# A change to a kernel

A Trainium2 kernel in raw Bass. Each change is traced through the code before it is run; then its result is given, and at the end why.

## The inputs

From the reference program:

~~~python
D_MODEL = 1024
BATCH = 1
SEQ = 1024
DEPTH = 1
MLA_HEADS = 8
QK_NOPE = 64
QK_ROPE = 32
V_HEAD = 64
Q_LORA = 256
KV_LORA = 128
ROPE_THETA = 10000.0
Q_BLOCK = 128
MLA_WIDTH = MLA_HEADS * V_HEAD
RWKV_HEADS = 8
RWKV_HEAD = 64
RWKV_WIDTH = RWKV_HEADS * RWKV_HEAD
DECAY_LORA = 64
A_LORA = 64
GATE_LORA = 128
GN_EPS = 64e-5
N_BRANCHES = 2
MIX_WIDTH = MLA_WIDTH + RWKV_WIDTH
FFN_HIDDEN = 2816
CONV_WIDTH = 3
NORM_EPS = 1e-6
MLA_COLS = Q_LORA + KV_LORA + QK_ROPE
RWKV_COLS = 3 * RWKV_WIDTH + A_LORA + 2 * DECAY_LORA + 2 * GATE_LORA
GATE_COLS = N_BRANCHES * D_MODEL
IN_COLS = MLA_COLS + RWKV_COLS + GATE_COLS
GLA_HEADS = 4
GLA_DK = 64
GLA_DV = 128
GLA_QK_WIDTH = GLA_HEADS * GLA_DK
GLA_WIDTH = GLA_HEADS * GLA_DV
GATE_RANK = 16
GATE_NORMALIZER = 16.0
CHUNK = 64
CONV_WIDTH_2 = D_MODEL // 2
CONV_GROUPS = 8
CONV_K = 3
MIX_WIDTH_2 = GLA_WIDTH + CONV_WIDTH_2
D_FF = int(math.ceil(8 * D_MODEL / 3 / 256) * 256)
COL_Q = GLA_QK_WIDTH
COL_K = GLA_QK_WIDTH
def setup_inputs(seed=0):
    out = dict(first_inputs(seed))
    for name, value in second_inputs(seed + 1).items():
        if name != "x":
            out[name + "_2"] = value
    return out
def setup_inputs(seed=0):
    import zlib
    import numpy as np
    out = dict(_drawn_inputs(seed))
    spreads = {}
    factors = {'q_a_norm_g': 8.0,
     'kv_a_norm_g': 8.0,
     'qn_norm_g': 8.0,
     'qr_norm_g': 8.0,
     'kn_norm_g': 8.0,
     'kr_norm_g': 8.0,
     'w2': 57.617,
     'ln_x_b': 14.53,
     'ffn_conv_b': 4.086,
     'b_gate_2': 8.0,
     'gla_norm_g_2': 24.45,
     'norm2_g_2': 5.06,
     'norm_f_g_2': 8.028,
     'a0': 6.959,
     'k_k': 5.621,
     'k_a': 5.123,
     'ln_x_g': 5.934,
     'norm_ffn_g': 2.739}
    for name, (base, spread) in spreads.items():
        noise = np.random.default_rng([zlib.crc32(name.encode()), seed]).standard_normal(out[name].shape)
        drawn = base * np.exp(spread * noise) if base else spread * noise
        out[name] = __import__('jax').numpy.asarray(drawn.astype(out[name].dtype))
    for name, factor in factors.items():
        out[name] = (out[name] * factor).astype(out[name].dtype)
    return out
~~~

## The kernel

This version passes the check below. Parts that the changes do not touch are left out, as marked.

~~~python
from contextlib import ExitStack
import math
import numpy as np
import concourse.bass as bass
from concourse import mybir
F32 = mybir.dt.float32
FR = mybir.dt.float32r
I32 = mybir.dt.int32
ACT = mybir.ActivationFunctionType
ALU = mybir.AluOpType
AX = mybir.AxisListType
P = 128
# ... lines 13 to 54 left out
        self.sems, self.value, self.frees, self.place, self.before, self.ends = {}, {}, {}, {}, {}, {}
# ... lines 56 to 65 left out
    def at(self, name, *key):
        if self.counting:
            return None, 1
        name, key = self.same.get((name, key), (name, key))
        return self.sems[name], self.value[name, key]
# ... lines 71 to 75 left out
    def dma(self, name, *key):
        return self.mark(name, key, 16)
# ... lines 78 to 98 left out
    def wait_ge(self, sem, value):
        if sem is not None and self.seen.get(id(sem), 0) < value:
            self.seen[id(sem)] = value
            self.e.wait_ge(sem, value)
    def sig(self, name, *key, frees=None):
        self.now = (name, key)
        if frees is not None and self.plan.counting:
            self.plan.frees.setdefault(frees, []).append(self.now)
        return self.plan.mark(name, key, 1)
# ... lines 108 to 168 left out
def program(nc, a, out):
    ctx = ExitStack()
    with ctx:
        plan = Plan(nc, ctx)
        at, end, dma = plan.at, plan.end, plan.dma
# ... lines 174 to 187 left out
        HT, AR, EX = [region(room, n, w) for n, w in (("HT", 8192), ("AR", 22528), ("EX", 4096))]
        room.close()
        HH, HL = [region(ctx, n, 8192, FR) for n in ("HH", "HL")]
# ... lines 191 to 210 left out
        ps = ctx.enter_context(nc.psum_tensor("ps", [P, 8, 512], F32))
# ... lines 212 to 227 left out
        HT3, HH3, HL3 = v3(HT, 8), v3(HH, 8), v3(HL, 8)
# ... lines 229 to 263 left out
        def mm(pe, o, l, r, start, stop, lax=False):
            if lax:
                return pe.e.matmul(o, l, r, start=start, stop=stop, skip_group_check=True)
            return pe.e.matmul(o, l, r, start=start, stop=stop)
        def tr(pe, o, i):
            return pe.e.transpose(o, i, ident)
        def cp(e, o, x):
            return e.e.activation(o, x, ACT.Copy)
        def tt(e, o, x, y, op):
            return e.e.tensor_tensor(o, x, y, op)
# ... lines 274 to 283 left out
        def first_loads(sp):
            for t in range(NT):
# ... lines 286 to 289 left out
                if t == 1:
                    for i in range(2):
                        g = slice(4 * i, 4 * i + 4)
# ... lines 293 to 316 left out
        def project(pe, t):
            b = take(pe, "mc", t)
            o, ts_ = ps[:, b, 0:416], slice(t * P, (t + 1) * P)
# ... lines 320 to 331 left out
        def norm1_ve(ve):
# ... lines 333 to 344 left out
            for t in range(NT):
# ... lines 346 to 351 left out
                for h in range(2):
                    hi, lo = [z[:, 4 * h:4 * h + 4, t * P:(t + 1) * P] for z in (HH3, HL3)]
                    ve.wait_ge(*at("ae_norm1", "hi", t, h))
                    tt(ve, lo, v3(NT1[h], 4), hi.bitcast(F32), ALU.subtract).then_inc(*ve.sig("ve_norm1", "lo", t, h))
                if t == 0:
                    for i in range(2):
                        g = slice(4 * i, 4 * i + 4)
                        ve.wait_ge(*at("ae_norm1", "wm", i))
                        tt(ve, WML3[:, g, :], WM3[:, g, :], WMH3[:, g, :].bitcast(F32),
                           ALU.subtract).then_inc(*ve.sig("ve_norm1", "wm", i))
# ... lines 362 to 364 left out
        def norm1_ae(ae):
            ae.wait_ge(*at("ve_norm1", "one"))
            ae.e.activation(sm(8, 1), sm(8, 1), ACT.Sqrt).then_inc(*ae.sig("ae_norm1", "table"))
            def high(t):
                for h in range(2):
                    ae.wait_ge(*at("ve_norm1", "ht", t, h))
                    cp(ae, HH3[:, 4 * h:4 * h + 4, t * P:(t + 1) * P], v3(NT1[h], 4)).then_inc(*ae.sig("ae_norm1", "hi", t, h))
            def weights(i):
                g = slice(4 * i, 4 * i + 4)
                ae.wait_ge(*at(f"dma_wm{i}", 0))
                cp(ae, WMH3[:, g, :], WM3[:, g, :]).then_inc(*ae.sig("ae_norm1", "wm", i))
# ... lines 376 to 397 left out
        def projected(ae, t):
            ae.wait_ge(*at("pe_mla", "mc", t))
            cp(ae, MC3[:, t, :], ps[:, bank("mc", t), 0:416]).then_inc(*ae.sig("ae_mla", "mc", t, frees=("mc", t)))
# ... lines 401 to 406 left out
        def first_hi(ae, s):
# ... lines 408 to 410 left out
            cp(ae, HI[s % 2], wtile(*FIRST[s])).then_inc(*ae.sig("ae_first", s))
        def first_lo(ge, s):
            ge.wait_ge(*at("ae_first", s))
            tt(ge, wrest(*FIRST[s]), wtile(*FIRST[s]), HI[s % 2].bitcast(F32), ALU.subtract).then_inc(*ge.sig("ge_first", s))
# ... lines 415 to 500 left out
        def rotate(ve, name, a4, b4, q):
# ... lines 502 to 512 left out
            tt(ve, a4, w[0], w[1], ALU.subtract).then_inc(*ve.sig("ve_mla", name, "a"))
# ... lines 514 to 602 left out
        def mla_ae(ae):
# ... lines 604 to 611 left out
            for t in range(NT):
                for hh in range(2):
                    ae.wait_ge(*at("pe_mla", "q", t, hh))
                    cp(ae, Q3[:, t, hh * 384:(hh + 1) * 384], ps[:, bank("q", t, hh), 0:384]).then_inc(
# ... lines 616 to 627 left out
            for h in range(8):
                if h == 1:
                    gates_ae(ae, 17, 18)
                for n, dst in enumerate((HQT[h % 3], HKT[h % 3])):
# ... lines 632 to 634 left out
                    cp(ae, dst[:, 512:1024], ps[0:96, bank("hT", h, n, 1), :]).then_inc(
                        *ae.sig("ae_mla", "hT", h, n, frees=("hT", h, n, 1)))
            ae.close("mla", "ae")
        def mla_ge(ge):
# ... lines 639 to 642 left out
            for h in range(8):
                ge.e.dma_start(a["v_d"][h].rearrange("p (t n) -> p t n", t=8), KV4[:, :, h, 64:128]).then_inc(
# ... lines 645 to 656 left out
        def mla_sp(sp):
# ... lines 658 to 660 left out
            for h in range(8):
                for n, src in enumerate((HQT[h % 3], HKT[h % 3])):
                    sp.wait_ge(*at("ve_mla", "hT", h, n))
                    sp.wait_ge(*at("ae_mla", "hT", h, n))
                    sp.e.dma_start(a["qk_d"][h, n], src).then_inc(*dma(f"dma_qk{h % 3}", h, n))
# ... lines 666 to 698 left out
        def shift_ae(ae):
            mla_over(ae)
            for ft in range(16):
# ... lines 702 to 704 left out
                for h in range(2):
                    ae.wait_ge(*at("pe_rw", "proj", ft, h))
                    cp(ae, RAW[s][0:n, 1 + 512 * h:513 + 512 * h], ps[0:n, bank("rw", ft, h), :]).then_inc(
# ... lines 708 to 713 left out
                if 1 <= ft < 13:
                    for g in range(2):
# ... lines 716 to 722 left out
                        cp(ae, u, v3(ps[:, bank("uT", ft - 1, g), :], 4)).then_inc(
# ... lines 724 to 762 left out
        def shift_ge(ge):
            for ft in range(16):
                first_lo(ge, 11 + ft)
                if 9 <= ft < 13:
                    cols_ = slice((ft - 9) * P, (ft - 8) * P)
# ... lines 768 to 790 left out
        def prep_pe(pe):
            pe.wait_ge(*at("dma_rows", "all"))
            def lora(t):
                sl = slice(t * P, (t + 1) * P)
# ... lines 795 to 819 left out
                    ae.e.activation(WB[t % 2][j], WB[t % 2][j], ACT.Sigmoid).then_inc(*ae.sig("ae_rw", "sig", t, nm))
                gates_ae(ae, *(GATES_AT[t - 1] if t else (18, 20)))
            ae.wait_ge(*at("ve_rw", "gg", 1, 7))
            ae.e.activation(GG, GG, ACT.Exp, scale=-EH).then_inc(*ae.sig("ae_rw", "gg"))
            ae.close("prep", "ae")
            gates_ae(ae, *GATES_AT[NT - 1])
        def prep_ve(ve):
            ve.wait_ge(*at("ae_rw", "ul", 15))
            ve.wait_ge(*at("pe_rw", "proj", 15, 1))
            ve.wait_ge(*at("dma_rows", "all"))
            ve.wait_ge(*at("ve_rw", "u", 15))
            ve.wait_ge(*at("ae_rw", "rn"))
            ts(ve, RN, RN, 1e-12, None, ALU.max, None).then_inc(*ve.sig("ve_rw", "rnmax"))
            ve.wait_ge(*at("ve_rw", "rnmax"))
            ve.e.reciprocal(RN, RN).then_inc(*ve.sig("ve_rw", "rninv"))
            ve.wait_ge(*at("ve_rw", "rninv"))
            ts(ve, RN, RN, -1.0, None, ALU.mult, None).then_inc(*ve.sig("ve_rw", "rnneg"))
            ve.wait_ge(*at("ve_rw", "rnneg"))
            for t in range(NT):
                aa, k2, kkn, bb, sgf, sgb, tm = WB[t % 2]
                if t >= 2:
                    ve.wait_ge(*at(f"dma_st{t % 2}", t - 2))
                    ve.wait_ge(*at("ve_rw", "bonus", t - 2))
                    ve.wait_ge(*at("pe_rw", "ct", t - 2))
                for nm, _, _, _, bias, j in LORA:
                    ve.wait_ge(*at("pe_rw", "lora", t, nm))
                    tt(ve, WB[t % 2][j], ps[:, bank("lora", t, nm), :], bias,
                       ALU.add).then_inc(*ve.sig("ve_rw", "lora", t, nm, frees=("lora", t, nm)))
                r_, k_ = UR[:, t, :], UK[:, t, :]
                tt(ve, kkn, k_, KKB, ALU.mult).then_inc(*ve.sig("ve_rw", "kkn0", t))
                ve.wait_ge(*at("ve_rw", "kkn0", t))
                tt(ve, v3(kkn, 8), v3(kkn, 8), bl(RN3[:, t, :], 64), ALU.mult).then_inc(*ve.sig("ve_rw", "kkn", t))
                ve.wait_ge(*at("ve_rw", "kkn", t))
                ve.wait_ge(*at("ae_rw", "sig", t, "a"))
                stt(ve, bb, kkn, -1.0, aa, ALU.mult, ALU.mult).then_inc(*ve.sig("ve_rw", "bb", t))
                stt(ve, tm, aa, -1.0, KAB, ALU.add, ALU.mult).then_inc(*ve.sig("ve_rw", "ka", t))
                ve.wait_ge(*at("ve_rw", "ka", t))
                stt(ve, k2, tm, 1.0, k_, ALU.add, ALU.mult).then_inc(*ve.sig("ve_rw", "k2", t))
                ve.wait_ge(*at("ve_rw", "k2", t))
                tt(ve, tm, r_, RKB, ALU.mult).then_inc(*ve.sig("ve_rw", "rr", t))
                ve.wait_ge(*at("ve_rw", "rr", t))
                tt(ve, tm, tm, k2, ALU.mult).then_inc(*ve.sig("ve_rw", "rrk", t))
                ve.wait_ge(*at("ve_rw", "rrk", t))
                red(ve, BS3[:, t, :], v3(tm, 8)).then_inc(*ve.sig("ve_rw", "bonus", t))
                ve.wait_ge(*at("pe_rw", "ct", t))
                ve.e.tensor_copy(CT3[:, t, :], ps[:, bank("ct", t), 0:16]).then_inc(
                    *ve.sig("ve_rw", "ct", t, frees=("ct", t)))
            ve.wait_ge(*at("ve_rw", "ct", NT - 1))
            for d in range(2):
                for i in range(8):
                    t = i if d == 0 else 7 - i
                    o, r1 = G4[:, d, i, :], CT3[:, t, d * 8:d * 8 + 8].rearrange("p (q c) -> p q c", c=2)
                    rest = r1[:, :, 1 - d]
                    if i < 7:
                        nx = CT3[:, t + 1 - 2 * d, d * 8:d * 8 + 8].rearrange("p (q c) -> p q c", c=2)[:, :, d]
                        tt(ve, o, rest, nx, ALU.add).then_inc(*ve.sig("ve_rw", "gg", d, i))
                    else:
                        ve.e.tensor_copy(o, rest).then_inc(*ve.sig("ve_rw", "gg", d, i))
            ve.close("prep", "ve")
        def prep_ge(ge):
            for t in range(NT):
                aa, k2, kkn, bb, sgf, sgb, tm = WB[t % 2]
                ge.wait_ge(*at("ve_rw", "bb", t))
                ge.wait_ge(*at("ve_rw", "k2", t))
                ge.wait_ge(*at("ae_rw", "sig", t, "b"))
                for j, src in ((0, UR[:, t, :]), (1, k2), (3, kkn), (4, bb), (5, sgf), (6, sgb)):
                    x = ge.e.dma_start(rw_d[t, j], src)
                    if j < 6:
                        x.then_inc(*dma(f"dma_st{t % 2}", t, j))
                    else:
                        x.then_inc(*dma(f"dma_st{t % 2}", t))
                gates_ge(ge, *(GATES_AT[t - 1] if t else (18, 20)))
            gates_ge(ge, *GATES_AT[NT - 1])
        def prep_sp(sp):
            gates_sp(sp, 18, 32)
        def prep_over(e):
            for g in ("pe", "ve", "ae"):
                e.wait_ge(*end("prep", g))
            e.wait_ge(*at("dma_st0", 6))
            e.wait_ge(*at("dma_st1", 7))
# ... lines 900 to 907 stand in the diff
        def apt(i):
# ... lines 909 to 922 stand in the diff
                if i < 64:
                    later(i)
                if i <= 64:
                    yield
                if i % 2 and i >= 3:
                    pv((i - 3) // 2)
                    yield
        def skip(*_):
            pass
        def att_sp(sp):
            def load(h):
# ... lines 934 to 953 stand in the diff
                    b = take(pe, "pT", i, g, banks=MAIN)
                    pe.wait_ge(*at("ve_att", "p", i))
                    for j in range(4):
                        x = tr(pe, ps[:, b, j * P:(j + 1) * P], APB[i % 2][:, (4 * g + j) * P:(4 * g + j + 1) * P])
                    x.then_inc(*pe.sig("pe_att", "pT", i, g))
# ... lines 959 to 964 stand in the diff
                        x = mm(pe, ps[cols_, b, 0:P], AVH[h % 2][:, j, :], apt(2 * m + y)[:, j * P:(j + 1) * P], j == 0, j == 7)
                x.then_inc(*pe.sig("pe_att", "pv", m))
            return att_steps(scores, transp, pv, skip)
        def att_ve(ve):
            def scale(i):
                rs = sm(272 + i % 4, 1)
                ve.wait_ge(*at("ae_att", "p", i))
                ve.e.reciprocal(rs, rs).then_inc(*ve.sig("ve_att", "inv", i))
                ve.wait_ge(*at("ve_att", "inv", i))
                ts(ve, APB[i % 2], APB[i % 2], rs, None, ALU.mult, None).then_inc(*ve.sig("ve_att", "p", i))
            def scores(i):
                m, nb = sm(256 + i % 4, 1), sm(264 + i % 4, 1)
                b = bank("sc", i)
                if i:
                    scale(i - 1)
                ve.wait_ge(*at("pe_att", "sc", i))
                red(ve, m, ps[:, b:b + 2, :].rearrange("p a b -> p (a b)"), ALU.max).then_inc(*ve.sig("ve_att", "max", i))
                ve.wait_ge(*at("ve_att", "max", i))
                ts(ve, nb, m, -SCALE, None, ALU.mult, None).then_inc(*ve.sig("ve_att", "nmax", i))
# ... lines 984 to 990 stand in the diff
                ae.wait_ge(*at("ve_att", "nmax", i))
                if i >= 2:
                    ae.wait_ge(*at("pe_att", "pT", i - 2, 1))
                ae.e.activation(APB[i % 2], ps[:, b:b + 2, :].rearrange("p a b -> p (a b)"), ACT.Exp,
                                bias=sm(264 + i % 4, 1), scale=SCALE,
                                accum_out=sm(272 + i % 4, 1)).then_inc(*ae.sig("ae_att", "p", i, frees=("sc", i)))
            def transp(i):
                for g in range(2):
                    ae.wait_ge(*at("pe_att", "pT", i, g))
                    if i < 2:
                        for j in range(2):
                            ae.wait_ge(*at(f"dma_gst{j}", 30 + j))
                    if i >= 4:
                        ae.wait_ge(*at("pe_att", "pv", i // 2 - 2))
                    cp(ae, apt(i)[:, 512 * g:512 * g + 512], ps[:, bank("pT", i, g), :]).then_inc(
                        *ae.sig("ae_att", "pT", i, g, frees=("pT", i, g)))
            def pv(m):
                h, q = divmod(m, 4)
                ae.wait_ge(*at("pe_att", "pv", m))
                if h >= 2:
# ... lines 1011 to 1017 stand in the diff
                    h = m // 4
                    ge.wait_ge(*at("ae_att", "o", m))
                    for g, half_ in enumerate(ROWS):
                        ge.e.dma_start(oa_d[64 * h:64 * h + 64, 512 * g:512 * g + 512], AOT[h % 2][half_, :]).then_inc(
                            *dma(f"dma_oa{h % 2}", h, g))
            return att_steps(skip, skip, pv, skip)
        class Scan:
            pass
        ROWS = slice(0, 64), slice(64, 128)
        def scan_memory(d):
            left = [[r, 0] for r in ([AR[:, 0:14336], EX], [X, AR[:, 16384:22528], W])[d]]
            def part(n):
                for x in left:
                    if x[0].shape[1] - x[1] >= n:
                        x[1] += n
                        return x[0][:, x[1] - n:x[1]]
                raise RuntimeError("no room")
            def heads(n):
                return part(n).rearrange("p (h n) -> p h n", h=4)
            def pair(n):
                return part(512 if n == 2 else 256 * n).rearrange("p (a h n) -> p a h n", a=n, h=4)
            c = Scan()
            c.M4 = part(2048).rearrange("p (h c n) -> p h c n", h=4, c=4)
            c.ART = part(1024).rearrange("p (q c n) -> p q c n", q=4, c=2)
            c.BT, c.KT = v3(part(512), 4), v3(part(512), 4)
            c.E = [part(512) for _ in range(3)]
            c.Rt, c.Kt, c.Bt, c.At = c.E[0], c.E[1], part(512), part(512)
            c.D1, c.D2, c.D4 = [pair(2) for _ in range(3)]
            c.r, c.k2, c.kkn, c.bb, c.sg = [part(512) for _ in range(5)]
            c.vb = [part(512) for _ in range(2)]
            c.An, c.G1, c.G2 = [heads(256) for _ in range(3)]
            c.DX, c.XA = pair(2), heads(256)
            c.plus = CS[:, len(CONST) * P:len(CONST) * P + P].rearrange("p (a n) -> p a n", a=2)
            c.X1, c.X2 = pair(3), pair(2)
            c.H2, c.T, c.V2 = [heads(256) for _ in range(3)]
            c.TT, c.Y, c.U = heads(512), heads(256), heads(256)
            c.SS, c.OB, c.spare = v3(part(256), 4), part(512), part(1024)
            c.TC = cst["TCF"] if d == 0 else cst["TCB"]
            first = CONST.index("SU" if d == 0 else "SL") * P
            c.mask2 = CS[:, first:first + 256]
            c.dN, c.dT, c.g1, c.g2 = [cst[n] for n in (("DL", "DU", "G1L", "G2L") if d == 0 else ("DU", "DL", "G1U", "G2U"))]
            return c
        SC = [scan_memory(d) for d in range(2)]
        MU, VR = sm(620, 128), sm(748, 128)
        def tile_of(d, i):
            return i if d == 0 else 7 - i
        def hv(b, n=512):
            return v3(ps[:, b, 0:n], 4)
        def two(b):
            return ps[:, b, :].rearrange("p (a h n) -> p a h n", a=2, h=4)
        def crossed(b):
            return ps[:, b:b + 2, :].rearrange("p g (m k) -> p (g m) k", m=2).rearrange("p h (a n) -> p a h n", a=4)
        def by_parity(b):
            return ps[:, b:b + 2, 0:P].rearrange("p j (q n) -> p j q n", q=2)
        def even_odd(ap):
            return ap.rearrange("p (q j) n -> p j q n", j=2)
        STEPS = 13
        def scan_sp(sp, d):
            c = SC[d]
            def load(i):
                t = tile_of(d, i)
                for dst, j in ((c.sg, 5 + d), (c.r, 0), (c.k2, 1), (c.kkn, 3)):
                    sp.e.dma_start(dst, rw_d[t, j]).then_inc(*dma(f"dma_ld{d}", i, j))
                sp.e.dma_start(c.bb, rw_d[t, 4]).then_inc(*dma(f"dma_ld{d}", i))
                if i >= 2:
                    sp.wait_ge(*at(f"pe_s{d}", "S", i - 2, 1))
                sp.e.dma_start(c.vb[i % 2], rw_d[t, 2]).then_inc(*dma(f"dma_v{d}{i % 2}", i))
            for i in range(8):
                if i == 0:
                    prep_over(sp)
                    load(0)
                yield
                yield
                if i < 7:
                    sp.wait_ge(*at(f"ve_s{d}", "T", i, 2))
                    sp.wait_ge(*at(f"ae_s{d}", "T", i, 3))
                    sp.wait_ge(*at(f"ge_s{d}", "K", i))
                    load(i + 1)
                for _ in range(2 * STEPS):
                    yield
                sp.wait_ge(*at(f"ve_s{d}", "om", i))
                sp.e.dma_start(o_d[d, tile_of(d, i)], c.OB).then_inc(*dma(f"dma_o{d}", i))
        def scan_pe(pe, d):
# ... lines 1101 to 1131 left out
            for i in range(8):
# ... lines 1133 to 1145 left out
                for u in range(2):
# ... lines 1147 to 1203 left out
                    for h in range(4):
                        z = slice(256 + 64 * h, 320 + 64 * h)
# ... lines 1206 to 1253 left out
                    for q in range(2):
                        z = slice(64 * q, 64 * q + 64)
# ... lines 1256 to 1273 left out
        def scan_ve(ve, d):
# ... lines 1275 to 1283 left out
            def less_own(i):
# ... lines 1285 to 1287 left out
                tt(ve, c.E[2], ps[:, bank(PEs, "tc", i), :], c.sg, ALU.subtract).then_inc(*ve.sig(VEs, "tc", i))
# ... lines 1289 to 1295 left out
            def centred(i):
# ... lines 1297 to 1304 left out
                tt(ve, o3, o3, bl(mu, 64), ALU.subtract).then_inc(*ve.sig(VEs, "om", i))
# ... lines 1306 to 1379 left out
        def scan_ae(ae, d):
            c, PEs, VEs, AEs, GEs = SC[d], f"pe_s{d}", f"ve_s{d}", f"ae_s{d}", f"ge_s{d}"
            src, dst = ROWS[d], ROWS[1 - d]
            def copy(o, x, nm, i, u):
                ae.wait_ge(*at(PEs, nm, i, u))
                cp(ae, o, x).then_inc(*ae.sig(AEs, nm, i, u, frees=(PEs, nm, i, u)))
# ... lines 1386 to 1396 left out
            for i in range(8):
                ae.wait_ge(*at(PEs, "T", i, 1))
                cp(ae, c.ART[:, :, 1, :], hv(bank(PEs, "T", i, 1))).then_inc(*ae.sig(AEs, "T", i, 1, frees=(PEs, "T", i, 1)))
                yield
                ae.wait_ge(*at(PEs, "T", i, 3))
                cp(ae, c.KT, hv(bank(PEs, "T", i, 3))).then_inc(*ae.sig(AEs, "T", i, 3, frees=(PEs, "T", i, 3)))
# ... lines 1403 to 1466 left out
        GT = [HT[:, 4096 + 512 * i:4608 + 512 * i] for i in range(4)]
        WO = [HT[:, 6144 + 512 * i:6656 + 512 * i] for i in range(4)]
        OAT3 = v3(HT[:, 0:4096], 4)
# ... lines 1470 to 1481 left out
        def half(h):
            return slice(512 * h, 512 * h + 512)
        def outa_sp(sp):
            def load(n):
                if n >= 4:
                    sp.wait_ge(*at("pe_mix", "a", 2 * (n - 4) + 1))
                sp.e.dma_start(WO[n % 4], a["w_o"][n][:, 0:512]).then_inc(*dma(f"dma_wo{n % 4}", n))
# ... lines 1489 to 1501 left out
            for n in range(4):
                load(n)
# ... lines 1504 to 1506 left out
            for n in range(8):
                if n + 4 < 8:
                    load(n + 4)
# ... lines 1510 to 1617 left out
        def gn_ae(ae):
            stored(ae, 0)
            for t in TORD:
                yield
                ae.wait_ge(*at("pe_mix", "gT", t))
                for j in range(2):
                    x = cp(ae, (EX[:, 2048:4096], AR[:, 12288:14336])[j].rearrange("p (a b) -> p a b", a=2)[:, :, t * P:(t + 1) * P],
# ... lines 1625 to 1670 left out
        def outb_ve(ve, sp):
            for h in range(2):
                for n in range(8):
# ... lines 1674 to 1685 left out
                    tt(ve, ML3[:, n, hs], mix(n, hs), HL3[:, n, hs].bitcast(F32),
                       ALU.subtract).then_inc(*ve.sig("ve_mix", "lo", h, n))
            ve.close("mix", "ve")
        def outb_ae(ae, sp):
            for h in range(2):
                for n in range(8):
# ... lines 1692 to 1694 left out
                    cp(ae, HL3[:, n, half(h)], mix(n, half(h))).then_inc(*ae.sig("ae_mix", "hi", h, n))
# ... lines 1696 to 1721 left out
        class Split:
# ... lines 1723 to 1737 left out
            def skip(self, n):
# ... lines 1739 to 1747 left out
        def split_ae(ae):
            def one(i):
# ... lines 1750 to 1754 left out
                cp(ae, whi(i), whole(i)).then_inc(*ae.sig("ae_split", i))
            return Split(one)
        def split_ve(ve):
            def one(i):
                ve.wait_ge(*at("ae_split", i))
                tt(ve, wlo(i), whole(i), whi(i).bitcast(F32), ALU.subtract).then_inc(
                    *ve.sig("ve_split", i, frees=("w", "split", i) if i else None))
            return Split(one)
        def split_pe(pe):
            return Split(skip)
        NTMP = [W1[:, 0:1024], W1[:, 1024:2048]]
        NTT = [v3(OTB, 4), v3(sm(512, 512), 4)]
        def norm_pe(pe, nm, banks):
# ... lines 1768 to 1773 left out
            return lambda bk: norm_steps(bk, skip, half_)
        def normal(t, h, kept):
            return v3(xt(t), 8)[:, 4 * h:4 * h + 4, :] if kept else NTT[h]
        def norm_ve(ve, nm, gain, over, kept=False):
# ... lines 1778 to 1785 left out
            def rest(t, h):
                hi, lo = [z[:, 4 * h:4 * h + 4, t * P:(t + 1) * P] for z in (HH3, HL3)]
                ve.wait_ge(*at("ae_" + nm, "hi", t, h))
                tt(ve, lo, normal(t, h, kept), hi.bitcast(F32), ALU.subtract).then_inc(*ve.sig("ve_" + nm, "lo", t, h))
# ... lines 1790 to 1806 left out
        def norm_ae(ae, nm, row_ready, over, kept=False):
# ... lines 1808 to 1817 left out
            def half_(t, h):
                ae.wait_ge(*at("ve_" + nm, "t", t, h))
                cp(ae, HH3[:, 4 * h:4 * h + 4, t * P:(t + 1) * P], normal(t, h, kept)).then_inc(
# ... lines 1821 to 1836 left out
        def token_sums(ve, nm, j):
# ... lines 1838 to 1840 left out
            tt(ve, k1, l1, k1, ALU.subtract).then_inc(*ve.sig("ve_" + nm, "TS", 1, j))
            ve.wait_ge(*at("ve_" + nm, "TS", 1, j))
            tt(ve, l1, l2, l1, ALU.subtract).then_inc(*ve.sig("ve_" + nm, "TS", 3, j))
            ve.wait_ge(*at("ve_" + nm, "TS", 3, j))
            tt(ve, l2, l2, k1, ALU.subtract).then_inc(*ve.sig("ve_" + nm, "TS", 2, j))
            ve.wait_ge(*at("ve_" + nm, "TS", 2, j))
            tt(ve, k2, k2, l2, ALU.subtract).then_inc(*ve.sig("ve_" + nm, "TS", 4, j))
        def sum_hi(ae, nm, i, j):
# ... lines 1849 to 1851 left out
            cp(ae, token_part(i, 0)[:, :, j * P:(j + 1) * P], token_sum(i, j)).then_inc(*ae.sig("ae_" + nm, "T", i, j))
        def sum_lo(ve, nm, i, j):
            ve.wait_ge(*at("ae_" + nm, "T", i, j))
            tt(ve, token_part(i, 1)[:, :, j * P:(j + 1) * P], token_sum(i, j),
               token_part(i, 0)[:, :, j * P:(j + 1) * P].bitcast(F32), ALU.subtract).then_inc(*ve.sig("ve_" + nm, "T", i, j))
        def feat_pe(pe, sp, nm, key, h_ready, ncol=P, step=8, banks=BANKS, final=False):
# ... lines 1858 to 1875 left out
        def tok_pe(pe, sp, bk, nm, nk, ncols, ah3, al3, a_ready, evac, from_norm=False, banks=MAIN, also=None):
            for tg in range(2):
                if from_norm:
                    bk.need(tg)
                for nh in range(ncols):
                    bs = []
                    for q in range(nk // 2):
# ... lines 1883 to 1887 left out
                        for n in range(8):
# ... lines 1889 to 1895 left out
                            js = slice((4 * tg + j) * P, (4 * tg + j + 1) * P)
# ... lines 1897 to 1911 left out
        def tok_steps(sp, bk, nk, ncols, evac, from_norm=False):
# ... lines 1913 to 1982 left out
        def part_hi(ae, f_, n):
# ... lines 1984 to 1995 left out
            cp(ae, part_slot(f_, n)[0], whole_part(f_, f, p)).then_inc(*ae.sig("ae_" + nm, "it", n))
        def part_lo(ve, f_, n):
# ... lines 1998 to 2001 left out
            tt(ve, lo, whole_part(f_, f, p), hi.bitcast(F32), ALU.subtract).then_inc(
                *ve.sig("ve_" + nm, "it", n, frees=("w", "split", first[f_] + 2 * f + (p == 4)) if p in (3, 4) else None))
        def ffn_ge(ge, f_, start_label):
            nm, i0 = "f" + f_, first[f_]
            def sums3(f):
# ... lines 2007 to 2015 left out
                tt(ge, s3, a11, a21, ALU.subtract).then_inc(*ge.sig("ge_" + nm, "S", f, 7))
                ge.wait_ge(*at("ge_" + nm, "S", f, 7))
                tt(ge, s2, a22, s3, ALU.subtract).then_inc(*ge.sig("ge_" + nm, "S", f, 6))
                tt(ge, a21, a21, a22, ALU.add).then_inc(*ge.sig("ge_" + nm, "S", f, 5))
            def sum4(f):
# ... lines 2021 to 2023 left out
                tt(ge, a12, a12, s2, ALU.subtract).then_inc(*ge.sig("ge_" + nm, "S", f, 3))
# ... lines 2025 to 2045 left out
            def first_sum(k):
# ... lines 2047 to 2055 left out
                hs(3, k, z[:, 1024:1536], x[:, 0:512], x[:, 512:1024], ALU.subtract)
            def last_sums(k):
# ... lines 2058 to 2060 left out
                hs(2, k, z[:, 512:1024], y[:, 512:1024], z[:, 1024:1536], ALU.subtract)
                ge.wait_ge(*at("ge_" + nm, "hs", 2, k))
                hs(4, k, z[:, 1536:2048], y[:, 0:512], z[:, 512:1024], ALU.subtract)
# ... lines 2064 to 2096 left out
        WIDE = [z[:, 1024 * k + 512 * h:1024 * k + 512 * h + 512]
                for k0, h in ((0, 0), (4, 0), (0, 1), (4, 1)) for k in range(k0, k0 + 4) for z in (HT, AR[:, 0:8192])]
# ... lines 2099 to 2123 left out
        def down_hi(ae, f_, n):
# ... lines 2125 to 2134 left out
            cp(ae, o[0], hraw(n)).then_inc(*ae.sig("ae_" + nm, "dh", n))
# ... lines 2136 to 2139 left out
            cp(ae, o[2], raw_weight(p, k)).then_inc(*ae.sig("ae_" + nm, "dw", n))
        def down_lo(ve, f_, n):
# ... lines 2142 to 2144 left out
            tt(ve, o[1], hraw(n), o[0].bitcast(F32), ALU.subtract).then_inc(*ve.sig("ve_" + nm, "dh", n))
            ve.wait_ge(*at("ae_" + nm, "dw", n))
            tt(ve, o[3], raw_weight(p, k), o[2].bitcast(F32), ALU.subtract).then_inc(*ve.sig("ve_" + nm, "dn", n))
        def weight_sum(ve, f_, i, k):
# ... lines 2149 to 2166 left out
            tt(ve, o, x, y, ALU.subtract).then_inc(*ve.sig("ve_" + nm, "T", i, k))
# ... lines 2168 to 2241 left out
        def ffn_pe(pe, sp, bk, f_, h_ready, then, start_label):
# ... lines 2243 to 2286 left out
            sp.skip(2 * (NF - F0))
# ... lines 2288 to 2320 left out
        def down_pe(pe, bk, f_):
# ... lines 2322 to 2325 left out
            def product(n, j):
# ... lines 2327 to 2334 left out
                o, js = ps[:, bank(nm + "d", letter, j), :], slice(j * P, (j + 1) * P)
# ... lines 2336 to 2393 left out
        def ffn_ae(ae, sp, bk, f_, then, start_label):
# ... lines 2395 to 2399 left out
            def gate_tile(f):
                for h in range(2):
                    ae.wait_ge(*at("pe_" + nm, f, 0, h))
                    x = ps[:, bank(nm, f, 0, h), :]
                    if conv:
                        cp(ae, RAWF[f][:, 1 + 512 * h:513 + 512 * h], x).then_inc(
# ... lines 2406 to 2419 left out
            sp.skip(2 * (NF - F0))
# ... lines 2421 to 2436 left out
            for n, (f, p) in enumerate(SEQ):
# ... lines 2438 to 2446 left out
                if p == 1:
# ... lines 2448 to 2452 left out
                    cp(ae, Z1, b).then_inc(*ae.sig("ae_" + nm, "z1", f))
                elif p == 6:
# ... lines 2455 to 2460 left out
                    cp(ae, Z2[f % 2], b).then_inc(*ae.sig("ae_" + nm, "z2", f))
                elif p == 7:
# ... lines 2463 to 2465 left out
                    cp(ae, Z3, b).then_inc(*ae.sig("ae_" + nm, "z3", f))
                elif p == 4:
                    ae.wait_ge(*at("pe_" + nm, "it", n))
                    up_free(ae, f_, f, start_label)
                    cp(ae, UP[f % 3][:, 0:512], b).then_inc(*ae.sig("ae_" + nm, "c21", f, frees=(nm, "a", f)))
# ... lines 2471 to 2479 left out
            down_steps(sp, bk, f_, lambda n: down_hi(ae, f_, n), skip, lambda p, which, js: (4 + j for j in js), rest())
        def ffn_ve(ve, sp, bk, f_, then, start_label):
# ... lines 2482 to 2521 left out
            sp.skip(2 * (NF - F0))
# ... lines 2523 to 2590 left out
            def rest():
# ... lines 2592 to 2620 left out
                hs(3, HSUM[:, 1024:1536], u0[:, 0:512], u0[:, 512:1024], ALU.subtract)
# ... lines 2622 to 2626 left out
                hs(2, HSUM[:, 512:1024], u1[:, 512:1024], HSUM[:, 1024:1536], ALU.subtract)
                yield
                ve.wait_ge(*at("ve_" + nm, "hs", 2))
                hs(4, HSUM[:, 1536:2048], u1[:, 0:512], HSUM[:, 512:1024], ALU.subtract)
# ... lines 2631 to 2636 left out
        ZFIRST, ZLATER = slice(0, 256), slice(256, 2048)
# ... lines 2638 to 2661 left out
        def proj2_ae(ae, sp, bk):
            def evac(t, nh):
# ... lines 2664 to 2666 left out
                if nh < 2:
                    cp(ae, (QK3, V23)[nh][:, t, :], ps[:, bank("tok2", t, nh), :]).then_inc(
# ... lines 2669 to 2688 left out
        def proj2_ve(ve, sp, bk):
# ... lines 2690 to 2712 left out
            for s in (ZFIRST, ZLATER):
                ve.wait_ge(*at("ae_zl", "ln", s.start))
                stt(ve, ZL[:, s], ZL[:, s], 0.0, ZT[:, s], ALU.min, ALU.subtract).then_inc(*ve.sig("ve_zl", "la", s.start))
# ... lines 2716 to 2745 left out
        def conv_ae(ae, sp):
            def after(j, n):
                if n == 0:
                    for h in range(2):
# ... lines 2750 to 2752 left out
                        cp(ae, CC[:, half(h)], ps[:, bank("cv", j, 0, h), :]).then_inc(
# ... lines 2754 to 2844 left out
        def gla_ae(ae):
            x_over(ae)
            for t in range(NT):
# ... lines 2848 to 2863 left out
                cp(ae, QKT, ps[:, bank("gT", t), :]).then_inc(*ae.sig("ae_gla", "T", t, frees=("gT", t)))
# ... lines 2865 to 2872 left out
                cp(ae, og, ps[:, bank("gO", t), :]).then_inc(*ae.sig("ae_gla", "O", t, frees=("gO", t)))
# ... lines 2874 to 2879 left out
        def gla_ve(ve):
            x_over(ve)
            ve.e.memset(SG, 0.0).then_inc(*ve.sig("ve_gla", "SG0"))
            for t in range(NT):
# ... lines 2884 to 2907 left out
                for c in range(2):
# ... lines 2909 to 2922 left out
                    for q in range(2):
                        z = slice(256 * q, 256 * q + 256)
# ... lines 2925 to 2960 left out
        def cat_ae(ae, h):
            ae.wait_ge(*end("gla", "pe"))
            for t in range(4 * h, 4 * h + 4):
                ae.wait_ge(*at("pe_cat", t))
                cp(ae, HH3[:, 0:4, t * P:(t + 1) * P], v3(ps[:, bank("ogT", t), :], 4)).then_inc(*ae.sig("ae_cat", t))
            ae.wait_ge(*at("ve_cv", "o", 3, 1))
            cp(ae, HH3[:, 4:8, half(h)], OC3[:, :, half(h)]).then_inc(*ae.sig("ae_cat", "c", h))
        def cat_ve(ve, h):
            ve.wait_ge(*end("gla", "pe"))
            for t in range(4 * h, 4 * h + 4):
                ve.wait_ge(*at("ae_cat", t))
                tt(ve, HL3[:, 0:4, t * P:(t + 1) * P], v3(ps[:, bank("ogT", t), :], 4),
                   HH3[:, 0:4, t * P:(t + 1) * P].bitcast(F32), ALU.subtract).then_inc(
                    *ve.sig("ve_cat", t, frees=("ogT", t)))
            ve.wait_ge(*at("ae_cat", "c", h))
            tt(ve, HL3[:, 4:8, half(h)], OC3[:, :, half(h)], HH3[:, 4:8, half(h)].bitcast(F32),
               ALU.subtract).then_inc(*ve.sig("ve_cat", "c", h))
# ... lines 2978 to 3027 left out
        def tensor_program(pe):
# ... lines 3029 to 3053 left out
            ffn_pe(pe, sp, bk, "2", lambda h: normed("n2", h), skip, "n2")
# ... lines 3055 to 3129 left out
        def sync_program(sp):
# ... lines 3131 to 3150 left out
            ffn_sp(sp, "2", skip)
# ... lines 3152 to 3174 left out
def kernel(**inputs):
# ... lines 3176 to 3222 left out
    a["qk_d"] = nc.dram_tensor("qk_d", [8, 2, 96, 1024], F32, kind="Internal").ap()
    a["v_d"] = nc.dram_tensor("v_d", [8, P, 512], F32, kind="Internal").ap()
# ... lines 3225 to 3233 left out
~~~

## The check

Each version is built for the chip and then run in the instruction-level simulator with its race detector on. The run must end, and the outputs must be finite and agree with the reference within bounds. A version can fail by a data race, a semaphore race, a deadlock, NaN or inf, wrong values, a read of memory that it has not written, or a refusal by the build. The simulator fills memory that was never written with NaN and refuses most reads of bytes that still belong to an earlier tile.

## Change 1, to the kernel above

~~~diff
--- before.py
+++ after.py
@@ -900,8 +900,8 @@
             e.wait_ge(*at("dma_uv0", 11))
             e.wait_ge(*at("dma_uv1", 11))
         MAIN, SIDE = BANKS[0:6], BANKS[6:8]
-        AQT = [HT[0:96, 2048 * i:2048 * i + 1024] for i in range(2)]
-        AKT = [HT[0:96, 2048 * i + 1024:2048 * i + 2048] for i in range(2)]
+        AQT, AKT = HT[0:96, 2048:3072], HT[0:96, 3072:4096]
+        AQH, AKH, AQL, AKL = [HH[0:96, 1024 * i:1024 * i + 1024] for i in range(4)]
         AVH = [v3(HT[:, 4096 + 512 * i:4608 + 512 * i], 8) for i in range(2)]
         APB = [HT[:, 5120 + 1024 * i:6144 + 1024 * i] for i in range(2)]
         AOT = [OTB, HT[:, 7168:7680]]
@@ -909,14 +909,17 @@
             return (W1[:, 0:1024], W1[:, 1024:2048], SC[0].spare, SC[1].spare)[i % 4]
         def head_tile(i):
             return i // 8, i % 8 // 2 + 4 * (i % 2)
-        def att_steps(scores, transp, pv, load, later=lambda i: None):
+        def att_steps(scores, transp, pv, load, later=lambda i: None, rounded=lambda h: None):
             load(0)
             yield
             for i in range(66):
-                if i % 8 == 4 and i // 8 + 1 < 8:
-                    load(i // 8 + 1)
                 if i < 64:
+                    if i % 8 == 0:
+                        rounded(i // 8)
+                        yield
                     scores(i)
+                    if i % 8 == 7 and i < 63:
+                        load(i // 8 + 1)
                     yield
                 if 1 <= i <= 64:
                     transp(i - 1)
@@ -934,20 +937,25 @@
                 x = h % 2
                 if h == 0:
                     sp.wait_ge(*at("pe_gate", 31))
+                else:
+                    sp.wait_ge(*at("pe_att", "sc", 8 * h - 1))
+                sp.e.dma_start(AQT, a["qk_d"][h, 0]).then_inc(*dma(f"dma_head{x}", h, "q"))
+                sp.e.dma_start(AKT, a["qk_d"][h, 1]).then_inc(*dma(f"dma_head{x}", h, "k"))
                 if h >= 2:
                     sp.wait_ge(*at("pe_att", "pv", 4 * (h - 2) + 3))
-                sp.e.dma_start(AQT[x], a["qk_d"][h, 0]).then_inc(*dma(f"dma_head{x}", h, "q"))
-                sp.e.dma_start(AKT[x], a["qk_d"][h, 1]).then_inc(*dma(f"dma_head{x}", h, "k"))
                 sp.e.dma_start(AVH[x], a["v_d"][h].rearrange("p (t n) -> p t n", t=8)).then_inc(*dma(f"dma_head{x}", h))
             return att_steps(skip, skip, skip, load)
         def att_pe(pe):
             def scores(i):
                 h, q = head_tile(i)
                 b = take(pe, "sc", i, n=2, banks=SIDE)
-                pe.wait_ge(*at(f"dma_head{h % 2}", h))
+                pe.wait_ge(*at("ve_att", "k", h))
+                qs = slice(q * P, (q + 1) * P)
                 for j in range(2):
-                    x = mm(pe, ps[:, b + j, :], AQT[h % 2][:, q * P:(q + 1) * P], AKT[h % 2][:, j * 512:(j + 1) * 512],
-                           True, True)
+                    o, ks = ps[:, b + j, :], slice(j * 512, (j + 1) * 512)
+                    mm(pe, o, AQH[:, qs], AKL[:, ks], True, False)
+                    mm(pe, o, AQL[:, qs], AKH[:, ks], False, False)
+                    x = mm(pe, o, AQH[:, qs], AKH[:, ks], False, True)
                 x.then_inc(*pe.sig("pe_att", "sc", i))
             def transp(i):
                 for g in range(2):
@@ -959,6 +967,7 @@
             def pv(m):
                 h = m // 4
                 b = take(pe, "pv", m, banks=MAIN)
+                pe.wait_ge(*at(f"dma_head{h % 2}", h))
                 pe.wait_ge(*at("ae_att", "pT", 2 * m + 1, 1))
                 for j in range(8):
                     for y, cols_ in enumerate(ROWS):
@@ -984,7 +993,12 @@
             def transp(i):
                 if i == 63:
                     scale(i)
-            return att_steps(scores, transp, skip, skip)
+            def rounded(h):
+                ve.wait_ge(*at("ae_att", "q", h))
+                tt(ve, AQL, AQT, AQH.bitcast(F32), ALU.subtract).then_inc(*ve.sig("ve_att", "q", h))
+                ve.wait_ge(*at("ae_att", "k", h))
+                tt(ve, AKL, AKT, AKH.bitcast(F32), ALU.subtract).then_inc(*ve.sig("ve_att", "k", h))
+            return att_steps(scores, transp, skip, skip, rounded=rounded)
         def att_ae(ae):
             def later(i):
                 b = bank("sc", i)
@@ -1011,7 +1025,13 @@
                     ae.wait_ge(*at(f"dma_oa{h % 2}", h - 2, 1))
                 cp(ae, AOT[h % 2][:, q * P:(q + 1) * P], ps[:, bank("pv", m), 0:P]).then_inc(
                     *ae.sig("ae_att", "o", m, frees=("pv", m)))
-            return att_steps(skip, transp, pv, skip, later=later)
+            def rounded(h):
+                ae.wait_ge(*at(f"dma_head{h % 2}", h, "k"))
+                if h:
+                    ae.wait_ge(*at("pe_att", "sc", 8 * h - 1))
+                cp(ae, AQH, AQT).then_inc(*ae.sig("ae_att", "q", h))
+                cp(ae, AKH, AKT).then_inc(*ae.sig("ae_att", "k", h))
+            return att_steps(skip, transp, pv, skip, later=later, rounded=rounded)
         def att_ge(ge):
             def pv(m):
                 if m % 4 == 3:
~~~

### Trace

1. Diff, in order.
   - Hunk 1: `AQT`, `AKT` become single buffers, HT columns 2048:3072 and 3072:4096, partitions 0:96. New float32r views `AQH, AKH, AQL, AKL` take HH columns 0:4096.
   - Hunk 2: `att_steps` gains a `rounded(h)` hook at i = 8h, and `load(h+1)` moves from i = 8h+4 to after `scores(8h+7)`.
   - Hunk 3: SP waits on `pe_att sc 8h-1` before the q and k loads. The `pv` wait now guards only the `AVH` load. PE scores wait on `ve_att k h` and use three matmuls per bank.
   - Hunk 4: PE `pv` gains the `dma_head` wait on key h.
   - Hunk 5: VE `rounded` writes `AQL`, `AKL`.
   - Hunk 6: AE `rounded` waits on `dma_head{h%2}` key (h, "k"), then writes `AQH`, `AKH`.

2. Buffers. HT columns 0:4096 held all four old q/k buffers, so 2048:4096 lies inside the old area. `AVH` at 4096:5120, `APB` at 5120:7168 and `AOT[1]` at 7168:7680 do not overlap it. HH has 8192 columns and four 1024-column views end at 4096. Could `AQH` of head 0 overwrite HH while the gate matmuls still read it? AE writes only after the head 0 loads, which SP issues after `pe_gate 31`. MATMULs complete in program order by the Trainium skill's page on TensorE, so every gate matmul up to 31 is finished. The gate bodies are left out, and no printed attention line reads HH for another purpose.

3. Operand legality. AE copies fp32 into a float32r SBUF destination, as `cp(ae, HH3[...], ...)` does. VE reads `AQT` and `AQH.bitcast(F32)`, both starting at partition 0, and writes a float32r view. The matmul has K = 96, M = 128, N = 512: one bank per output, with both operands float32r.

4. Accumulation, for i = 0 with `b` the pair 6,7. For j = 0: `mm(..., True, False)`, then `(False, False)`, then `(False, True)`. One start clears the bank, two matmuls add, and the j = 1 group uses the other bank. No other group opens between them in a bank. The sum is Qh·Kl + Ql·Kh + Qh·Kh, which is the intended product. The increment is on the last matmul, so it covers all six.

5. Does every reader follow its writer? PE waits for `ve_att k h`. VE emits q then k; k waits on `ae_att k h`, which follows `ae_att q h` on AE. Thus all four HH views are written before `scores(8h)`. For the seven later tiles of the head nothing rewrites them: the next AE `rounded` waits on `pe_att sc 8h-1`. VE inherits that order through `ae_att q h`. The HH reuse closes.

6. Does the single `AQT`/`AKT` survive reuse? For h = 1, SP waits on `pe_att sc 7`. That score followed `ve_att k 0`, which followed both AE copies and both VE subtractions of head 0. All four readers of the fp32 tile are therefore done. For h = 7 the same holds with `sc 55`.

7. Can the hooks deadlock? At i = 8 AE reaches `rounded(1)` after `later(7)`, since `later` runs in step i = 7. VE has emitted `nmax 7` in `scores(7)`. PE issues `sc 7` once `p 6` frees banks 6 and 7; AE has done `later(6)`. SP then loads head 1, AE copies, VE subtracts, PE continues. VE runs `rounded(1)` before `scale(7)`, and `p 7` is not needed by AE `rounded(1)`. For h = 2 SP also waits on `pv 3`, issued by PE at i = 9, ahead of `sc 15`. At the end, i = 63 loads nothing because of `i < 63`. No cycle appears.

8. The V load. `pv(m)` waits on `dma_head{h%2}` key h, the last of the head's three marks. `AVH[x]` reuse for h = 2 waits on `pv 3`. Both close.

9. The DMA semaphore. SP issues, for h = 0:
   `sp.e.dma_start(AQT, ...).then_inc(*dma("dma_head0", 0, "q"))` with mark 16,
   `sp.e.dma_start(AKT, ...)` with mark 32,
   then at once `sp.e.dma_start(AVH[0], ...)` with mark 48, because `if h >= 2` is false.
   AE now executes `ae.wait_ge(*at("dma_head0", 0, "k"))`, a wait for 32. Can something other than q and k bring the semaphore to 32? All three DMAs are in flight on one semaphore. V can contribute its increments while k or q is unfinished, for example 16 from q and 16 from V, or partial counts from all three.

10. Does a queue order close that? The Trainium skill's DMA page states that completion is not FIFO per issuing engine, and that two DMAs in flight sharing one semaphore let the later one's early completions fill the earlier one's wait. For HWDGE the unused 16 − k counts are even written at once. So a value of 32 is not proof that `AKT` landed. AE could copy stale or unwritten `AKT` bytes into `AKH`.

11. Was such a wait in the passing version? Its score wait was `at("dma_head...", h)`, the mark of the last DMA, value 48 for h = 0; the "q" and "k" keys were never waited on. Likewise `prep_pe` waits on "all", and `dma_oa` is waited on at g = 1, the last part. The new wait on a middle mark with a later DMA outstanding is the new element. `self.same` in `at` could rename a key, but its filling is left out; the printed lines give "k" its own mark.

12. Other heads. For h = 1 on `dma_head1`, the wait is again 32 with V issued immediately. For h = 2 on `dma_head0`, marks are 64, 80, 96, and the wait is 80. V waits only on `pv 3`, which PE issued before `sc 15`, so V is issued straight after k as well. The fault recurs in every head. The earlier head's 48 had fully landed, since `pv` waited on it before `sc 15`, so no mixing across heads occurs.

13. Weighing. Buffers, accumulation, engine order and progress all close. The remaining fault is AE's wait on the middle count of a semaphore shared by three unordered DMAs, present from head 0 on any schedule. The possible stale read of `AKT` is its consequence, but the ambiguous wait is met first. The forecast is that the race detector reports a semaphore race on `dma_head0`.

Verdict before the run: it fails with a semaphore race (chance of passing: 9 in 100).

### Result

The version failed with a semaphore race.

~~~text
SemaphoreRace: Activation (I-27883) waits for semaphore $214 dma_head0 >= 32, which can be met by SP (I-33336) (incremented it to 16), SP (I-33337) (incremented it to 32) and also by SP (I-33337) (incremented it to 32), SP (I-33338) (incremented it to 48): on hardware the wait may pass after either.
~~~

## Trying a fix

Step 9 found it: I-33336, I-33337 and I-33338 are the `AQT`, `AKT` and `AVH` loads, and Activation I-27883 is `rounded`'s wait for 32. The repair must make that wait count all three loads; key `h` does so without another semaphore.

~~~diff
--- before.py
+++ after.py
@@ -1027,5 +1027,5 @@
                     *ae.sig("ae_att", "o", m, frees=("pv", m)))
             def rounded(h):
-                ae.wait_ge(*at(f"dma_head{h % 2}", h, "k"))
+                ae.wait_ge(*at(f"dma_head{h % 2}", h))
                 if h:
                     ae.wait_ge(*at("pe_att", "sc", 8 * h - 1))
~~~

At 48 every load counted by `dma_head0` is complete, and head 2's loads come only after `sc 15`, so nothing later can meet the wait. AE now also depends on V, whose load for head h waits for `pv 4h-5`; PE issues that in step 8h-7, before AE needs it in step 8h, so no cycle forms. The remaining risk is a fault behind this message, for instance if HH and HT likely share memory, which the left-out lines decide. Chance of passing: 85 in 100.

The patched version passed the check.

The run confirms that waiting for all three loads removes the race and that progress holds; the patched version was not run on a chip. The fault is cured with more order than needed: AE's rounding, which reads only q and k, now also waits for V. "The repair must make that wait count all three loads" is too strong: counting V on a semaphore of its own would also do. The forecast's shared memory of HH and HT is a guess at left-out lines. The wait on `pv 4h-5` exists only from head 2 on: the V loads of heads 0 and 1 have no such wait.

## Why change 1 failed

Where a wait for at least a count counts DMA increments, an increment that it did not count is safe only when ordered after the wait or after the increments that it counted; V's is ordered after neither. The Trainium skill's DMA page supplies the reason: completion is not FIFO per issuing engine. Before the change, scores waited for the last mark of the head's three loads, 48 for heads 0 and 1. On a chip the page reports stale data from such shared counts, so harm is possible there (not run).

The trace in hindsight. The forecast was right. Steps 9 and 10 decided it, and both hold. The result's value of 32 also settles the doubt in step 11 about `self.same`, whose filling is left out: the key "k" kept its own mark. Step 9 offered q plus V as an example of an early pass, while the message names k plus V; both follow from the same sharing. Step 2 rested on left-out gate bodies for the reuse of HH; the patched version passed with that reuse unchanged.

To carry over. When a change adds or moves a wait for at least a count, or an increment on the same semaphore, check each increment that the wait does not count: where the wait counts DMA increments, it must be ordered after the wait or after the increments that the wait counts. If it is ordered after neither, a count of DMA increments does not show which transfers have landed.
